# A change to a kernel

A Trainium2 kernel in raw Bass. Each change is traced through the code before it is run; then its result is given, and at the end why.

## The inputs

From the reference program:

~~~python
D_MODEL = 2048
BATCH = 1
SEQ = 512
DEPTH = 1
CONV_WIDTH = D_MODEL // 2
CONV_KERNEL = 31
N_HEADS = 8
HEAD_DIM = D_MODEL // (4 * N_HEADS)
V_DIM = 2 * HEAD_DIM
ATTN_WIDTH = N_HEADS * V_DIM
QK_WIDTH = 2 * N_HEADS * HEAD_DIM
Q_BLOCK = 128
NORM_EPS = 1e-6
SPLITS = (CONV_WIDTH, CONV_WIDTH, CONV_WIDTH, QK_WIDTH, QK_WIDTH, ATTN_WIDTH, ATTN_WIDTH, D_MODEL, D_MODEL)
IN_WIDTH = 3 * CONV_WIDTH + 2 * QK_WIDTH + 2 * ATTN_WIDTH + 2 * D_MODEL
_first_inputs = first_inputs
_narrow_inputs = first_inputs
CTX_LEN = 256
GRID_W = 64
D_MIX = D_MODEL
D_GDN = D_MIX // 2
D_RWKV = D_MIX - D_GDN
GDN_HEAD = 128
GDN_HEADS = D_GDN // GDN_HEAD
RWKV_HEAD = 64
RWKV_HEADS = D_RWKV // RWKV_HEAD
CONV_K = 5
CHUNK = 64
LORA_W = 96
LORA_A = 96
EPS = 1e-6
GN_EPS = 64e-5
GDN_COLS = 4 * D_GDN + 4 * GDN_HEADS
RWKV_SHIFT_COLS = 3 * D_RWKV + 2 * LORA_W + 2 * LORA_A
RWKV_COLS = RWKV_SHIFT_COLS + D_RWKV
IN_COLS = GDN_COLS + RWKV_COLS
_first_inputs_2 = second_inputs
def setup_inputs(seed=0):
    out = dict(first_inputs(seed))
    for name, value in second_inputs(seed + 1).items():
        if name != "x":
            out[name + "_2"] = value
    return out
def setup_inputs(seed=0):
    import zlib
    import numpy as np
    out = dict(_drawn_inputs(seed))
    spreads = {}
    factors = {'gdn_a_log_2': 2.824,
     'gdn_norm_g_2': 2.85,
     'rwkv_k_k_2': 2.701,
     'rwkv_gn_g_2': 2.968,
     'rwkv_gn_b_2': 3.024}
    for name, (base, spread) in spreads.items():
        noise = np.random.default_rng([zlib.crc32(name.encode()), seed]).standard_normal(out[name].shape)
        drawn = base * np.exp(spread * noise) if base else spread * noise
        out[name] = jnp.asarray(drawn.astype(out[name].dtype))
    for name, factor in factors.items():
        out[name] = (out[name] * factor).astype(out[name].dtype)
    return out
~~~

## The kernel

This version passes the check below. Parts that the changes do not touch are left out, as marked.

~~~python
import math
from contextlib import ExitStack
import numpy as np
import concourse.bass as bass
from concourse import mybir
F32 = mybir.dt.float32
F32R = mybir.dt.float32r
ALU = mybir.AluOpType
ACT = mybir.ActivationFunctionType
AX = mybir.AxisListType
P = 128
D = 2048
KT = D // P
T = 512
TT = T // P
TC = 256
TA = T + TC
BANK = 512
# ... lines 19 to 21 left out
CK = 31
# ... lines 23 to 27 left out
C = 64
NCH = TA // C
# ... lines 30 to 32 left out
RH, RD = 16, 64
RP = RH // 2
LW = 96
GW = 1024
GRID = 64
# ... lines 38 to 55 left out
class Stage:
# ... lines 57 to 65 left out
    def sb(self, name, shape, dtype=F32):
        return self.ctx.enter_context(self.nc.sbuf_tensor(f"{self.name}_{name}", shape, dtype))
# ... lines 68 to 72 left out
    def sems(self, name, n):
        return [self.sem(f"{name}{k}") for k in range(n)]
# ... lines 75 to 78 left out
def constants(nc, k):
    with Stage(nc, "const") as st:
        done = st.sem("done")
        with nc.Block() as block:
            @block.gpsimd
            def _(pool):
# ... lines 85 to 89 left out
                link(nc.gpsimd.memset(k.bd64[:], 0.0))
                link(nc.gpsimd.memset(k.bd64[0:64, 0:64], 1.0))
                link(nc.gpsimd.memset(k.bd64[64:P, 64:P], 1.0))
# ... lines 93 to 102 left out
def modulation(nc, vecs, w, mod):
    n = len(vecs)
    blocks = 2 * D // BANK
    with Stage(nc, f"mod{n}") as st:
# ... lines 107 to 113 left out
        w_ready, stored = st.sems("w_ready", 2), st.sems("stored", 2)
        vlink, alink = st.sem("vlink"), st.sem("alink")
        with nc.Block() as block:
# ... lines 117 to 126 left out
            def _(act_e):
# ... lines 128 to 131 left out
                with act_e.Fori(0, blocks // 2) as i:
                    for u in range(2):
                        act_e.wait_ge(ev, 2 * i + u + 3)
                        act_e.dma_start(mod[:, bass.ds(i * (2 * BANK) + u * BANK, BANK)], row[:, u, :]).then_inc(stored[u], 16)
                for u in range(2):
                    act_e.wait_ge(stored[u], 16 * (blocks // 2) + 16)
# ... lines 138 to 151 left out
            def _(dve):
# ... lines 153 to 157 left out
                for u in range(2):
                    dve.sem_inc(stored[u], 16)
                with dve.Fori(0, blocks // 2) as i:
                    link.enter(i, 2)
                    for u in range(2):
                        dve.wait_ge(mm, 2 * i + u + 1)
                        dve.wait_ge(stored[u], 16 * i + 16)
# ... lines 165 to 167 left out
def norm_transpose(nc, k, name, x, norm_g, mod_row, hT, at):
    n = x.shape[0] // P
    with Stage(nc, name) as st:
# ... lines 171 to 178 left out
        loaded, x_in, squared, var, root, normed, tr, ev = (
            st.sem(s) for s in ("loaded", "x_in", "squared", "var", "root", "normed", "tr", "ev"))
        vlink, alink = st.sem("vlink"), st.sem("alink")
        mod, b_ada = mod_row
        with nc.Block() as block:
            @block.sync
            def _(sp):
                sp.dma_start(xs[:], x.rearrange("(t p) d -> p t d", p=P)).then_inc(x_in, 16)
# ... lines 187 to 193 left out
            def _(act_e):
                link = Link(act_e, alink)
                act_e.wait_ge(x_in, 16)
# ... lines 197 to 233 left out
def project(nc, name, hT, w, segments):
    with Stage(nc, name) as st:
# ... lines 236 to 239 left out
        w_ready, w_split = st.sems("w_ready", 2), st.sems("w_split", 2)
        mm, ev, stored = st.sems("mm", 4), st.sems("ev", 4), st.sems("stored", 4)
        high_ok = st.sems("high_ok", 2)
# ... lines 243 to 259 left out
        with nc.Block() as block:
# ... lines 261 to 270 left out
            def _(pe):
                for slot in range(4):
                    pe.sem_inc(mm[slot], 1)
                def multiply(b, u, i, count, used, seg, looped):
                    _, _, nt, width, _, tokens = seg
                    for c in range(nt):
# ... lines 277 to 279 left out
                        for first, end in ((0, T), (T, TA)):
                            if end > tokens:
                                continue
                            for kt in range(KT):
                                for n, (x, y) in enumerate(TERMS):
                                    last = nc.tensor.matmul(ps[0:width, slot, first:end], wb[:, c, x, kt, 0:width], hT[:, y, kt, first:end],
# ... lines 286 to 303 left out
            def _(act_e):
                for slot in range(4):
                    act_e.sem_inc(ev[slot], 1)
                    act_e.sem_inc(stored[slot], 16)
                def evacuate(b, u, i, count, used, seg, looped):
                    _, _, nt, width, rows, n = seg
                    for c in range(nt):
                        slot = 2 * u + c
                        act_e.wait_ge(mm[slot], used[slot] + 2)
                        act_e.wait_ge(stored[slot], 16 * used[slot] + 16)
                        nc.scalar.activation(out[0:width, slot, 0:n], ps[0:width, slot, 0:n], ACT.Copy).then_inc(ev[slot], 1)
                        act_e.wait_ge(ev[slot], used[slot] + 2)
                        act_e.dma_start(rows[bass.ds(b * (nt * width) + c * width, width), 0:n],
                                        out[0:width, slot, 0:n]).then_inc(stored[slot], 16)
                used = walk(act_e, evacuate)
                for slot in range(4):
                    act_e.wait_ge(stored[slot], 16 * used[slot] + 16)
# ... lines 321 to 335 left out
class Projection:
    def __init__(self, nc, st, hT, w):
# ... lines 338 to 341 left out
        self.w_in = st.sems("w_in", 2)
# ... lines 343 to 367 left out
class Conv:
# ... lines 369 to 387 left out
        self.link = Link(dve, self.s["chain"])
# ... lines 389 to 400 left out
    def taps_of(self, dve, proj, i, part):
        link, nc = self.link, self.nc
        acc, u = self.convT[:, i, :], self.up[:, i % 2]
        first, end = (1 + 5 * part if part else 0), min(CK, 6 + 5 * part)
# ... lines 405 to 408 left out
        for j in range(first, end):
# ... lines 410 to 466 left out
class Attention:
    def __init__(self, nc, st, k, lams, subln_g, attnT, room):
# ... lines 469 to 484 left out
        names = ("loaded", "dist_ok", "lam_a", "lam_v", "sc_done", "biased", "exped", "weights", "tr", "tr_out", "v_tr", "v_out",
                 "pv", "o_sq", "ms", "var", "root", "o_out", "chain", "achain", "pchain")
# ... lines 487 to 493 left out
        nc, link = self.nc, Link(pool, self.s["pchain"])
# ... lines 495 to 498 left out
        link(nc.gpsimd.affine_select(out=self.dist[:], in_=self.dist[:], compare_op=ALU.is_ge, fill=-1e30, base=T - P,
                                     pattern=[[-1, 2 * T - P]], channel_multiplier=1))
        pool.sem_inc(self.s["dist_ok"], 1)
    def start_act(self, act_e):
        self.alink = Link(act_e, self.s["achain"])
# ... lines 504 to 508 left out
        link = self.link = Link(dve, self.s["chain"])
# ... lines 510 to 597 left out
        nc, link, sc, stat = self.nc, self.link, self.sc, self.stat
# ... lines 599 to 609 left out
        nc, link, sc = self.nc, self.link, self.sc
# ... lines 611 to 623 left out
        nc, link = self.nc, self.link
# ... lines 625 to 632 left out
class Modulator:
# ... lines 634 to 636 left out
    def __init__(self, nc, st, k, parts):
# ... lines 638 to 645 left out
        names = ("v_in", "v_ok", "v_act", "mm", "sums", "rows", "taken", "chain")
        self.s = {n: st.sem("m_" + n) for n in names}
        self.w_in, self.stored = st.sems("mw_in", 2), st.sem("mstored")
        self.blocks = [(w.rearrange("(g j p) c -> g p j c", p=P, j=self.GROUP), c, mod, rows)
                       for _, w, mod, rows, first, end in parts for c in range(first, end, self.COLS)]
        self.groups = len(self.blocks) * (KT // self.GROUP)
    def load_vectors(self, sp):
        sp.wait_ge(self.s["v_ok"], 2)
        for j, v in enumerate(self.vectors):
            sp.dma_start(self.act[:, :, j], v.rearrange("(k p) -> p k", p=P), allow_slow_non_contiguous=True).then_inc(self.s["v_in"], 16)
# ... lines 656 to 659 left out
        link = Link(dve, self.s["chain"])
# ... lines 661 to 663 left out
    def silu(self, act_e):
        n = len(self.vectors)
        act_e.wait_ge(self.s["v_in"], 16 * n)
# ... lines 667 to 690 left out
    def store(self, act_e, b):
        _, c, mod, rows = self.blocks[b]
        act_e.wait_ge(self.s["sums"], b + 1)
        if b > 0:
            act_e.wait_ge(self.stored, 16 * b)
        self.nc.scalar.activation(self.row[:], self.ps[0:4, 1, :], ACT.Copy).then_inc(self.s["rows"], 1)
        act_e.wait_ge(self.s["rows"], b + 1)
        act_e.dma_start(mod[:, c:c + self.COLS], self.row[rows]).then_inc(self.stored, 16)
    def finish(self, act_e):
        act_e.wait_ge(self.stored, 16 * len(self.blocks))
class Gates:
    def __init__(self, nc, st, p1):
        self.nc, self.p1 = nc, p1
        self.out = st.sb("gout", [P, 2, T])
        self.stored = st.sems("gstored", 2)
    def take(self, act_e, proj, n):
        _, col, g = tile_of(n)
        if g >= 2:
            act_e.wait_ge(self.stored[g % 2], 16 * (g // 2))
        self.nc.scalar.activation(self.out[:, g % 2, :], proj.ps[:, n % 2, :], ACT.Sigmoid).then_inc(proj.ev, 1)
        act_e.wait_ge(proj.ev, n + 1)
        act_e.dma_start(self.p1[col:col + P, :], self.out[:, g % 2, :]).then_inc(self.stored[g % 2], 16)
    def finish(self, act_e):
        for u in range(2):
            act_e.wait_ge(self.stored[u], 16 * 16)
# ... lines 716 to 844 left out
def merge(nc, k, p1, convT, attnT, w_conv_out, w_attn_out, mergedT):
    CT = CW // P
    NB = D // P
    with Stage(nc, "merge") as st:
# ... lines 849 to 855 left out
        w_in, g_in = st.sems("w_in", 2), st.sems("g_in", 2)
# ... lines 857 to 917 left out
def tokens_product(nc, name, actT, w, y):
    NB = D // BANK
    QUARTERS = 4
    KQ = KT // QUARTERS
    with Stage(nc, name) as st:
# ... lines 923 to 927 left out
        ev = st.sems("ev", 2)
        w_in, w_split, mm, done = st.sems("w_in", 2), st.sems("w_split", 2), st.sems("mm", 2), st.sem("done")
# ... lines 930 to 932 left out
        with nc.Block() as block:
# ... lines 934 to 958 left out
            def _(dve):
                link = Link(dve, vlink)
                for b, q, n in parts:
                    if b == 0:
                        ks = slice(q * KQ, (q + 1) * KQ)
                        link(split(nc, link, pair[:, 0, ks], pair[:, 1, ks], actT[:, ks, :]))
# ... lines 965 to 975 left out
def add_gated(nc, name, x, y, gate_mod, gate_bias, g_post, out, final_g):
    with Stage(nc, name) as st:
# ... lines 978 to 983 left out
        x_in, loaded, squared, var, root, ready, stored = (
            st.sem(n) for n in ("x_in", "loaded", "squared", "var", "root", "ready", "stored"))
        vlink, alink = st.sem("vlink"), st.sem("alink")
        g_extra = g_post if g_post is not None else final_g
        with nc.Block() as block:
            @block.sync
            def _(sp):
                sp.dma_start(xs[:], x.rearrange("(t p) d -> p t d", p=P)).then_inc(x_in, 16)
# ... lines 992 to 994 left out
                for t in range(TT):
                    sp.wait_ge(ready, t + 1)
                    sp.dma_start(out[t * P:(t + 1) * P, :], xs[:, t, :]).then_inc(stored, 16)
                sp.wait_ge(stored, 16 * TT)
# ... lines 999 to 1011 left out
            def _(dve):
# ... lines 1013 to 1020 left out
                if g_post is not None:
# ... lines 1022 to 1024 left out
                    dve.wait_ge(x_in, 16)
# ... lines 1026 to 1029 left out
                else:
                    dve.wait_ge(x_in, 16)
# ... lines 1032 to 1041 left out
G_COLS = 2 * G_CH + G_TOK
R_COLS = 8 * C + 1
class Mixer:
    def __init__(self, st):
# ... lines 1046 to 1048 left out
        self.loaded, self.stored, self.chain, self.tick = (st.sem(x) for x in ("mx_in", "mx_st", "mchain", "mtick"))
def mix(nc, pool, m, p2, mu):
    tiles, quarter = SHIFT // P, SHIFT // 4
    link = Link(pool, m.chain)
# ... lines 1053 to 1064 left out
    def shift(tile, pieces, w):
# ... lines 1066 to 1069 left out
        for p, n, q in pieces:
            r = slice(p, p + n)
            gx, gd = (y[r, 0:T].rearrange("p (a b) -> p a b", b=GRID) for y in (m.x, m.dx))
            sub = lambda to, a, b: link(nc.gpsimd.tensor_tensor(to, a, b, ALU.subtract))
            def neg(to, a):
                pool.sem_inc(m.tick, 1)
                link(nc.gpsimd.tensor_scalar(to, a, -1.0, None, ALU.mult))
            if q == 0:
                sub(gd[:, :, 1:], gx[:, :, :-1], gx[:, :, 1:])
                neg(gd[:, :, 0:1], gx[:, :, 0:1])
            elif q == 1:
                sub(gd[:, :, :-1], gx[:, :, 1:], gx[:, :, :-1])
                neg(gd[:, :, GRID - 1:], gx[:, :, GRID - 1:])
            elif q == 2:
                sub(gd[:, 1:], gx[:, :-1], gx[:, 1:])
                neg(gd[:, 0:1], gx[:, 0:1])
            else:
                sub(gd[:, :-1], gx[:, 1:], gx[:, :-1])
                neg(gd[:, T // GRID - 1:], gx[:, T // GRID - 1:])
# ... lines 1089 to 1096 left out
        pool.sem_inc(m.tick, 1)
        link(nc.gpsimd.tensor_scalar(m.dx[:, 0:w], m.dx[:, 0:w], m.m[:, 0:1], None, ALU.mult))
        link(nc.gpsimd.tensor_tensor(m.x[:, 0:w], m.x[:, 0:w], m.dx[:, 0:w], ALU.add))
        pool.sem_inc(m.tick, 1)
        pool.dma_start(rows, m.x[:, 0:w]).then_inc(m.stored, 16)
        pool.wait_ge(m.stored, tile * 16 + 16)
        pool.sem_inc(m.tick, 1)
# ... lines 1104 to 1117 left out
def delta_prep(nc, k, p2, conv_w, a_log, dt_bias, mu, g_scr, systems):
    W = TA + 8
    CO = T + 4
    A = 2 * 32
    with Stage(nc, "gprep") as st:
# ... lines 1123 to 1125 left out
        gx = st.sb("gx", [A, 3, TA])
# ... lines 1127 to 1139 left out
        ob = st.sb("ob", [P, NCH, G_COLS])
        ps_a = st.ps("ps_a", [P, 3 * BANK])
        ps_b = st.ps("ps_b", [P, 3 * BANK])
        ps_c = st.ps("ps_c", [P, 2 * BANK])
        names = ("zeroed", "loaded", "g_tr", "g_x", "g_e", "x_in", "x_free", "conv", "silu", "squared", "sums", "var",
                 "root", "sel_ok", "kq_ok", "bc", "diff", "eg_out", "em_ok", "em_out", "prod", "n_ok", "tok_k",
                 "tok_v", "k_out", "v_out", "ob_ok", "stored")
# ... lines 1147 to 1149 left out
        with nc.Block() as block:
# ... lines 1151 to 1154 left out
            def _(sp):
# ... lines 1156 to 1165 left out
                with sp.Fori(0, GH) as i:
                    sp.wait_ge(s["x_free"], i + 1)
                    for j in range(3):
                        rows = bass.ds(i * P + j * GW, P)
                        sp.dma_start(pad[:, j, 2:2 + T], p2[rows, 0:T]).then_inc(s["x_in"], 16)
                        if j:
                            sp.dma_start(pad[:, j, T + 6:T + 6 + TC], p2[rows, T:TA]).then_inc(s["x_in"], 16)
            @block.scalar
            def _(act_e):
# ... lines 1175 to 1179 left out
                link(nc.scalar.activation(gx[:, 0, :], gx[:, 0, :], ACT.Exp, scale=-1.0))
                act_e.sem_inc(s["g_e"], 1)
                act_e.sem_inc(s["stored"], 48)
                with act_e.Fori(0, GH) as i:
# ... lines 1184 to 1206 left out
                    link(nc.scalar.activation(ob[:, :, G_CH - 1:2 * G_CH:G_CH], total[:], ACT.Exp))
                    act_e.sem_inc(s["em_out"], 1)
                    act_e.wait_ge(s["tok_v"], i + 1)
                    link(nc.scalar.activation(ob[:, :, 2 * G_CH + C:2 * G_CH + C + GD], ps_a[:].rearrange("p (c v) -> p c v", v=GD), ACT.Copy))
                    act_e.sem_inc(s["v_out"], 1)
                    act_e.wait_ge(s["ob_ok"], i + 1)
                    act_e.dma_start(g_scr[:, bass.ds(i, 1)].rearrange("c h p x -> p (c h) x"), ob[:]).then_inc(s["stored"], 16)
                    for d in range(2):
                        rows = systems[d, 0:NCH * GH, :].rearrange("(c h) (s t) -> h s c t", h=GH, t=C)
                        act_e.dma_start(rows[bass.ds(i, 1)].rearrange("h s c t -> (h s) c t"),
                                     nb[64 * d:64 * d + 64]).then_inc(s["stored"], 16)
                link.leave(GH)
                act_e.wait_ge(s["stored"], 48 * GH + 48)
            @block.vector
            def _(dve):
# ... lines 1222 to 1227 left out
                x, (e, y, acc) = gT[0:A, :], (gx[:, n, :] for n in range(3))
# ... lines 1229 to 1245 left out
                for d in range(2):
# ... lines 1247 to 1253 left out
                    before = gx[rows, 0, 0:NCH * RUNS].rearrange("p (c b) -> p c b", b=RUNS)
# ... lines 1255 to 1273 left out
                with dve.Fori(0, GH) as i:
# ... lines 1275 to 1281 left out
                    dve.wait_ge(s["x_in"], 80 * i + 80)
# ... lines 1283 to 1304 left out
                    link(nc.vector.tensor_scalar(inv[:, 1, :], ps_b[:, 0:TA], EPS, float(GD), ALU.add, ALU.mult))
# ... lines 1306 to 1313 left out
                    dve.wait_ge(s["stored"], 48 * i + 48)
                    link(nc.vector.tensor_scalar(ob[:, :, G_COLS - 1:G_COLS], over(b_h, 1), 1.0, None, ALU.mult))
# ... lines 1316 to 1318 left out
                    prod = ps_b[:].rearrange("p (c j t) -> p c j t", j=2, t=C)
                    link(nc.vector.tensor_tensor(em[:], em[:], gmask(1), ALU.mult))
                    link(nc.vector.tensor_tensor(ob[:, :, 2 * G_CH:2 * G_CH + C], prod[:, :, 1, :], em[:], ALU.mult))
# ... lines 1322 to 1326 left out
                    link(nc.vector.tensor_tensor(ob[:, :, 2 * G_CH + C + GD:2 * G_CH + C + 2 * GD], ps_a[:].rearrange("p (c v) -> p c v", v=GD),
# ... lines 1328 to 1330 left out
                    for d in range(2):
                        link(nc.vector.tensor_tensor(ob[:, :, G_CH * d:G_CH * d + 2 * C].rearrange("p c (j t) -> p c j t", t=C), kq[:],
# ... lines 1333 to 1337 left out
            def _(pe):
# ... lines 1339 to 1348 left out
                with pe.Fori(0, GH) as i:
# ... lines 1350 to 1358 left out
                    for j, ps in enumerate((ps_a, ps_b)):
# ... lines 1360 to 1364 left out
                    for c in range(NCH):
                        for d in range(2):
                            last = nc.tensor.matmul(ps_b[64 * d:64 * d + 64, c * P:(c + 1) * P], kq[:, c, 0, :],
# ... lines 1368 to 1382 left out
class Solver:
    def __init__(self, st, name, room=None):
# ... lines 1385 to 1387 left out
        self.n_in, self.y_out, self.chain, self.tick = (
            st.sem(name + x) for x in ("n_in", "y_out", "chain", "tick"))
        self.rows = self.n[:, 0:C * C]
def invert(eng, ops, link, m, d):
# ... lines 1392 to 1395 left out
        a, after = (slice(j, HC), slice(0, j)) if d else (slice(0, j + 1), slice(j + 1, HC))
# ... lines 1397 to 1401 left out
    eng.sem_inc(m.tick, 1)
# ... lines 1403 to 1409 left out
def solve(nc, pool, link, m, systems, batch, d, before):
# ... lines 1411 to 1414 left out
    pool.sem_inc(m.tick, 1)
    pool.dma_start(rows, m.rows).then_inc(m.y_out, 16)
    pool.wait_ge(m.y_out, before * 16 + 16)
    pool.sem_inc(m.tick, 1)
# ... lines 1419 to 1424 left out
def head_output(nc, k, name, p2, z_row, oT, gain, offset, bonus, slots, yT, at):
    tiles = GW // P
    rwkv = bonus is not None
    norm = k.bd64 if rwkv else k.ones
    width = RD if rwkv else GD
    eps = GN_EPS if rwkv else EPS
    with Stage(nc, name) as st:
# ... lines 1432 to 1441 left out
        with nc.Block() as block:
            @block.sync
            def _(sp):
                by_tile = lambda x: x.rearrange("(t p) n -> p t n", p=P)
                sp.dma_start(z[:], by_tile(p2[z_row:z_row + GW, 0:T])).then_inc(loaded, 16)
                if rwkv:
                    sp.dma_start(bo[:], by_tile(bonus)).then_inc(loaded, 16)
# ... lines 1449 to 1452 left out
            @block.tensor
            def _(pe):
                if rwkv:
                    for t in range(tiles):
                        last = nc.tensor.matmul(ps[:, t, :], norm[:], oT[:, t, :], start=True, stop=True)
                else:
                    pe.wait_ge(folded, 1)
                    for c, slot in enumerate(slots):
                        for t in range(tiles):
                            last = nc.tensor.matmul(ps[:, t, c * C:(c + 1) * C], slot[:, t * P:(t + 1) * P], fold[:], start=True, stop=True)
                last.then_inc(sums, 1)
                pe.wait_ge(squared, 1)
                for t in range(tiles):
                    last = nc.tensor.matmul(ps[:, t, :], norm[:], sq[:, t, :], start=True, stop=True)
                last.then_inc(sums, 1)
            @block.scalar
            def _(act_e):
                link = Link(act_e, alink)
                act_e.wait_ge(loaded, 16 * loads)
                link(nc.scalar.activation(z[:], z[:], ACT.Silu))
                act_e.sem_inc(z_act, 1)
                act_e.wait_ge(centred, 1)
                link(nc.scalar.activation(sq[:], oT[:], ACT.Square))
                act_e.sem_inc(squared, 1)
                act_e.wait_ge(var, 1)
                link(nc.scalar.activation(sq[:], sq[:], ACT.Sqrt))
                act_e.sem_inc(root, 1)
            @block.vector
            def _(dve):
                link = Link(dve, vlink)
                if rwkv:
                    dve.wait_ge(sums, 1)
                    link(nc.vector.scalar_tensor_tensor(oT[:], ps[:], -1.0 / width, oT[:], ALU.mult, ALU.add))
                else:
                    link(nc.vector.tensor_tensor(fold[:], k.ident[:, 0:C], k.ident[:, C:P], ALU.add))
                    dve.sem_inc(folded, 1)
                    dve.wait_ge(sums, 1)
                    link(nc.vector.tensor_copy(oT[:], ps[:]))
                dve.sem_inc(centred, 1)
                dve.wait_ge(sums, 2)
                link(nc.vector.tensor_scalar(sq[:], ps[:], 1.0 / width, eps, ALU.mult, ALU.add))
                dve.sem_inc(var, 1)
                dve.wait_ge(root, 1)
                link(nc.vector.reciprocal(sq[:], sq[:]))
                link(nc.vector.tensor_tensor(oT[:], oT[:], sq[:], ALU.mult))
                dve.wait_ge(z_act, 1)
                for t in range(tiles):
                    if rwkv:
                        link(nc.vector.tensor_scalar(oT[:, t, :], oT[:, t, :], vec[:, 0, t:t + 1], vec[:, 1, t:t + 1], ALU.mult, ALU.add))
                    else:
                        link(nc.vector.tensor_scalar(oT[:, t, :], oT[:, t, :], vec[:, 0, 0:1], None, ALU.mult))
                if rwkv:
                    link(nc.vector.tensor_tensor(oT[:], oT[:], bo[:], ALU.add))
                link(nc.vector.tensor_tensor(yT[:, at:at + tiles, :], oT[:], z[:], ALU.mult))
class RwkvPrep:
    N, M_RB, M_K, AR, TOK = 0, C, 2 * C, 4 * C, 6 * C
    def __init__(self, nc, st, k, p2, w0, w_up, a0, a_up, k_k, k_a, r_k, r_scr, v_scr, bonus, systems):
        self.nc, self.k, self.p2, self.r_scr, self.v_scr, self.bonus_out, self.systems = nc, k, p2, r_scr, v_scr, bonus, systems
        self.ups, self.vectors = (w_up, a_up), (w0[0], w0[1], a0[0], a0[1], k_k, k_a, r_k)
        tiles = GW // P
        self.up = st.sb("up", [LW, 3, 2, 2, P])
        self.low = st.sb("low", [LW, 2, 2, TA])
        self.vec = st.sb("vec", [P, 7, tiles])
        self.reset = st.sb("reset", [P, TA])
        self.r_in = st.sb("r_in", [P, 3, T])
        self.k_in, self.v_in = (st.sb(n, [P, 3, TA]) for n in ("k_in", "v_in"))
        self.kk = st.sb("kk", [P, 2, TA])
        self.sw, self.g, self.bT, self.kT = (st.sb(n, [P, 2, TA]) for n in ("sw", "g", "bT", "kT"))
# ... lines 1521 to 1527 stand in the diff
        self.ps_m = st.ps("ps_m", [P, 3 * BANK])
# ... lines 1529 to 1537 stand in the diff
        return self.vec[:, j, i:i + 1]
    def load_all(self, sp):
        for d in range(2):
            for j, row in enumerate((OFF_R + 3 * GW, OFF_R + 3 * GW + 2 * LW)):
                sp.dma_start(self.low[:, j, d, :], self.p2[row + d * LW:row + (d + 1) * LW, :]).then_inc(self.s["loaded"], 16)
        for j, v in enumerate(self.vectors):
            sp.dma_start(self.vec[:, j, :], v.rearrange("(t p) -> p t", p=P), allow_slow_non_contiguous=True).then_inc(self.s["loaded"], 16)
    def load(self, sp, i):
        u = i % 3
        if i >= 3:
            sp.wait_ge(self.s["x_free"], i - 2)
        rows = lambda at: slice(at + i * P, at + (i + 1) * P)
        sp.dma_start(self.r_in[:, u], self.p2[rows(OFF_R), 0:T]).then_inc(self.x_in[u], 16)
        sp.dma_start(self.k_in[:, u], self.p2[rows(OFF_R + GW), :]).then_inc(self.x_in[u], 16)
        sp.dma_start(self.v_in[:, u], self.p2[rows(OFF_R + 2 * GW), :]).then_inc(self.x_in[u], 16)
        for d in range(2):
            for j, w in enumerate(self.ups):
                sp.dma_start(self.up[:, u, j, d, :], w[d][:, rows(0)]).then_inc(self.x_in[u], 16)
    def start(self, dve):
        nc = self.nc
        link = self.link = Link(dve, self.s["vchain"])
        link(nc.vector.memset(self.reset[:], 1.0))
        link(nc.vector.memset(self.reset[:, 0:TA:C], 0.0))
        for d in range(2):
            link(nc.vector.memset(self.ob[d][:, T // C:NCH, self.AR + C:self.AR + 2 * C], 0.0))
        dve.wait_ge(self.s["loaded"], 16 * 11)
    def start_act(self, act_e):
        self.alink = Link(act_e, self.s["achain"])
        act_e.wait_ge(self.s["loaded"], 16 * 11)
        self.alink(self.nc.scalar.activation(self.low[:, 0], self.low[:, 0], ACT.Tanh))
        act_e.sem_inc(self.s["low_ok"], 1)
    def tt(self, out, x, y, op=ALU.mult):
        return self.link(self.nc.vector.tensor_tensor(out, x, y, op))
    def scale_keys(self, dve, i):
        dve.wait_ge(self.x_in[i % 3], 112 * (i // 3) + 112)
        self.link(self.nc.vector.tensor_scalar(self.kk[:, i % 2], self.k_in[:, i % 3], self.column(4, i), None, ALU.mult))
        dve.sem_inc(self.s["t1"], 1)
    def square(self, act_e, i):
        act_e.wait_ge(self.s["t1"], i + 1)
        self.alink(self.nc.scalar.activation(self.ex[:, i % 2, 0, 0, :], self.kk[:, i % 2], ACT.Square))
        act_e.sem_inc(self.s["squared"], 1)
    def variance(self, dve, i):
        dve.wait_ge(self.s["norms"], i + 1)
        self.link(self.nc.vector.tensor_scalar(self.ex[:, i % 2, 0, 1, :], self.ps_n[:, 0:TA], EPS, None, ALU.add))
        dve.sem_inc(self.s["var"], 1)
    def root(self, act_e, i):
        act_e.wait_ge(self.s["var"], i + 1)
        self.alink(self.nc.scalar.activation(self.ex[:, i % 2, 0, 1, :], self.ex[:, i % 2, 0, 1, :], ACT.Sqrt))
        act_e.sem_inc(self.s["root"], 1)
    def normalise(self, dve, i):
        dve.wait_ge(self.s["root"], i + 1)
        inverse = self.ex[:, i % 2, 0, 1, :]
        self.link(self.nc.vector.reciprocal(inverse, inverse))
        self.tt(self.kk[:, i % 2], self.kk[:, i % 2], inverse)
    def decay_gate(self, act_e, i, d):
        act_e.wait_ge(self.s["zw"], 2 * i + d + 1)
        self.alink(self.nc.scalar.activation(self.sw[:, d], self.ps_n[:, 0:TA], ACT.Sigmoid, bias=self.column(d, i)))
        act_e.sem_inc(self.s["w_out"], 1)
    def rate_gate(self, act_e, i, d):
        act_e.wait_ge(self.s["za"], 2 * i + d + 1)
        if i >= 2:
            act_e.wait_ge(self.s["ops_ok"], 2 * (i - 1))
        self.alink(self.nc.scalar.activation(self.rate[:, i % 2, d], self.ps_n[:, 0:TA], ACT.Sigmoid, bias=self.column(2 + d, i)))
        act_e.sem_inc(self.s["a_out"], 1)
    def add_up(self, dve, i, d):
        gd, gxd, swd, chunks = self.g[:, d], self.gx[:, i % 2, d], self.sw[:, d], self.chunks
        dve.wait_ge(self.s["w_out"], 2 * i + d + 1)
        self.link(self.nc.vector.tensor_scalar(swd, swd, -math.exp(-0.5), None, ALU.mult))
        self.link(self.nc.vector.tensor_tensor_scan(gd, self.reset[:], swd, 0.0, ALU.mult, ALU.add))
        if d == 0:
            self.tt(gxd, gd, swd, ALU.subtract)
        else:
            whole = chunks(gd)[:, :, C - 1:C].to_broadcast([P, NCH, C])
            self.tt(chunks(gxd), whole, chunks(gd), ALU.subtract)
            self.tt(gd, gxd, swd, ALU.add)
        dve.sem_inc(self.s["g_ok"], 1)
    def exponentials(self, act_e, i, d):
        act_e.wait_ge(self.s["g_ok"], 2 * i + d + 1)
        gx, ex = self.gx[:, i % 2, d], self.ex[:, i % 2, d]
        self.alink(self.nc.scalar.activation(gx, gx, ACT.Exp))
        self.alink(self.nc.scalar.activation(ex[:, 0, :], self.g[:, d], ACT.Exp))
        self.alink(self.nc.scalar.activation(ex[:, 1, :], self.g[:, d], ACT.Exp, scale=-1.0))
# ... lines 1620 to 1649 stand in the diff
        mask = self.k.mask[:, d].rearrange("p j t -> p (j t)").unsqueeze(1).to_broadcast([P, NCH, P])
        self.tt(self.ob[d][:, :, col:col + P], self.ps_m[:].rearrange("p (c x) -> p c x", x=P), mask)
# ... lines 1652 to 1658 stand in the diff
        self.nc.tensor.matmul(self.ps_n[:, 0:BANK], lhs, rhs[:, 0:BANK], start=True, stop=True)
        self.nc.tensor.matmul(self.ps_n[:, BANK:TA], lhs, rhs[:, BANK:TA], start=True, stop=True).then_inc(self.s[sem], 1)
    def products(self, pe, sem, lhs, rhs, ps, width):
        pe.sem_inc(self.s["tick"], 1)
        for c in range(NCH):
            for h in range(2):
                r = slice(64 * h, 64 * h + 64)
                last = self.nc.tensor.matmul(ps[r, c * width:(c + 1) * width], lhs[r, c * C:(c + 1) * C], rhs(r, c), start=True, stop=True)
        last.then_inc(self.s[sem], 1)
    def unit(self, r, c):
        return self.k.ident[r, r]
    def norms(self, pe, i):
        pe.wait_ge(self.s["squared"], i + 1)
        if i > 0:
            pe.wait_ge(self.s["a_out"], 2 * i)
        self.product(self.k.bd64[:], self.ex[:, i % 2, 0, 0, :], "norms")
    def decay_product(self, pe, i, d):
        if d == 0:
            pe.wait_ge(self.s["var"], i + 1)
        else:
            pe.wait_ge(self.s["a_out"], 2 * i + 1)
        self.product(self.up[:, i % 3, 0, d, :], self.low[:, 0, d, :], "zw")
    def rate_product(self, pe, i, d):
        pe.wait_ge(self.s["w_out"], 2 * i + d + 1)
        self.product(self.up[:, i % 3, 1, d, :], self.low[:, 1, d, :], "za")
    def turn_values(self, pe, i):
        if i > 0:
            pe.wait_ge(self.s["k_out"], 2 * i)
        self.products(pe, "tokv", self.v_in[:, i % 3], self.unit, self.ps_t, C)
    def matrix(self, pe, i, d, name):
        n = 4 * i + 2 * d + (name == "mk")
        pe.wait_ge(self.s["ops_ok"], 2 * i + d + 1)
        if n > 0:
            pe.wait_ge(self.s["m_out"], n)
        self.products(pe, name, self.bT[:, d] if name == "mb" else self.kT[:, d],
                      lambda r, c: self.ob[d][r, c, self.AR:self.AR + P], self.ps_m, P)
    def turn_b(self, pe, i, d):
        if d == 0:
            pe.wait_ge(self.s["v_out"], i + 1)
        else:
            pe.wait_ge(self.s["k_out"], 2 * i + 1)
        self.products(pe, "tokb", self.bT[:, d], self.unit, self.ps_t, C)
    def turn_k(self, pe, i, d):
        pe.wait_ge(self.s["b_out"], 2 * i + d + 1)
        self.products(pe, "tokk", self.kT[:, d], self.unit, self.ps_t, C)
# ... lines 1704 to 1710 stand in the diff
            act_e.wait_ge(self.s["v_st"], 16 * i)
        self.alink(self.nc.scalar.activation(self.vt[:], self.chunks(self.ps_t[:, 0:TA]), ACT.Copy))
        act_e.sem_inc(self.s["v_out"], 1)
        act_e.dma_start(self.v_scr[:, :, i:i + 1].rearrange("c p q v -> p (c q) v"), self.vt[:]).then_inc(self.s["v_st"], 16)
    def tokens_out(self, act_e, i, d, name):
        col = self.TOK if name == "tokb" else self.TOK + C
        act_e.wait_ge(self.s[name], 2 * i + d + 1)
        self.alink(self.nc.scalar.activation(self.ob[d][:, :, col:col + C], self.chunks(self.ps_t[:, 0:TA]), ACT.Copy))
        act_e.sem_inc(self.s["b_out" if name == "tokb" else "k_out"], 1)
    def store(self, act_e, i, d):
        act_e.wait_ge(self.s["m_out"], 4 * i + 2 * d + 2)
        for h in range(2):
            rows = self.systems[d, NCH * GH:SYS, :].rearrange("(q h c) (s t) -> (q h) s c t", c=NCH, h=2, t=C)
            act_e.dma_start(rows[2 * i + h:2 * i + h + 1].rearrange("q s c t -> (q s) c t"),
                            self.ob[d][64 * h:64 * h + 64, :, 0:C]).then_inc(self.stored[d], 16)
# ... lines 1726 to 1737 stand in the diff
        solver = Solver(st, "s")
        with nc.Block() as block:
            @block.gpsimd
            def _(pool):
                link = Link(pool, solver.chain)
                for n, (batch, d) in enumerate(((0, 0), (0, 1), (1, 0), (1, 1))):
                    if batch == 1:
                        pool.wait_ge(m.stored[d], 48 * RP // 2)
                    solve(nc, pool, link, solver, systems, batch, d, n)
            @block.sync
            def _(sp):
                m.load_all(sp)
                for i in range(RP):
                    m.load(sp, i)
            @block.tensor
            def _(pe):
                pe.wait_ge(m.s["low_ok"], 1)
                for i in range(-1, RP):
                    if i + 1 < RP:
                        m.norms(pe, i + 1)
                    if i >= 0:
                        m.turn_values(pe, i)
                        m.matrix(pe, i, 0, "mb")
                    if i + 1 < RP:
                        m.decay_product(pe, i + 1, 0)
                    if i >= 0:
                        m.turn_b(pe, i, 0)
                    if i + 1 < RP:
                        m.rate_product(pe, i + 1, 0)
                    if i >= 0:
                        m.turn_k(pe, i, 0)
                        m.matrix(pe, i, 0, "mk")
                    if i + 1 < RP:
                        m.decay_product(pe, i + 1, 1)
                    if i >= 0:
                        m.matrix(pe, i, 1, "mb")
# ... lines 1774 to 1783 stand in the diff
                for i in range(-1, RP):
                    if i + 1 < RP:
                        m.square(act_e, i + 1)
                    if i >= 0:
                        m.values_out(act_e, i)
                    if i + 1 < RP:
                        m.root(act_e, i + 1)
                        m.decay_gate(act_e, i + 1, 0)
                    if i >= 0:
                        m.tokens_out(act_e, i, 0, "tokb")
                    if i + 1 < RP:
                        m.rate_gate(act_e, i + 1, 0)
                    if i >= 0:
                        m.tokens_out(act_e, i, 0, "tokk")
                    if i + 1 < RP:
                        m.decay_gate(act_e, i + 1, 1)
                        m.rate_gate(act_e, i + 1, 1)
# ... lines 1801 to 1811 stand in the diff
            @block.vector
            def _(dve):
                m.start(dve)
                for i in range(-1, RP):
                    if i + 1 < RP:
                        m.scale_keys(dve, i + 1)
                    if i >= 0:
                        m.operands(dve, i, 0)
                    if i + 1 < RP:
                        m.variance(dve, i + 1)
                    if i >= 0:
                        m.operands(dve, i, 1)
                        m.mask(dve, i, 0, "mb")
                    if i + 1 < RP:
                        m.normalise(dve, i + 1)
                    if i >= 0:
                        m.mask(dve, i, 0, "mk")
                    if i + 1 < RP:
                        m.add_up(dve, i + 1, 0)
                    if i >= 0:
                        m.mask(dve, i, 1, "mb")
                    if i + 1 < RP:
                        m.add_up(dve, i + 1, 1)
                    if i >= 0:
                        m.mask(dve, i, 1, "mk")
                        m.add_bonus(dve, i)
class DeltaScan:
    H = GH // 2
    def __init__(self, nc, st, g_scr, systems, slots):
        self.nc, self.g_scr, self.systems, self.slots = nc, g_scr, systems, slots
        self.chan = st.sb("gchan", [P, 2, 2, GH, G_CH])
        self.tok = st.sb("gtok", [P, 2, GH, G_TOK])
        self.inv = st.sb("ginv", [P, 3, GH, C])
        self.mid = st.sb("gmid", [P, GH, HC])
        self.state = st.sb("gstate", [P, 2, 2, self.H, GD])
        self.y = st.sb("gy", [P, 2, self.H, GD])
        self.work = [st.ps(f"gwork{g}", [P, BANK]) for g in range(2)]
        self.far, self.po = st.ps("gfar", [P, BANK]), st.ps("go", [P, BANK])
        self.px = st.ps("gpx", [P, GH, HC])
        names = ("free", "ks_ok", "y_ok", "vn_ok", "v_ok", "o_ok", "st_ok", "s_out", "init", "mid_ps", "mid_ok", "off_ps",
                 "inv_ok", "zeroed", "o_out")
        self.s = {n: st.sem("g" + n) for n in names}
        self.loaded, self.inv_in = st.sems("gloaded", 2), st.sems("ginv_in", 3)
        self.vlink = st.sem("gvlink")
    def load(self, sp, k):
        u = k % 2
        if k >= 2:
            sp.wait_ge(self.s["free"], k - 1)
        for d in range(2):
            r = slice(64 * d, 64 * d + 64)
            rows = self.g_scr[STEPS[k][d]].rearrange("h p x -> p h x")
            sp.dma_start(self.chan[:, u, d], rows[:, :, G_CH * d:G_CH * (d + 1)]).then_inc(self.loaded[u], 16)
            sp.dma_start(self.tok[r, u], rows[r, :, 2 * G_CH:G_COLS]).then_inc(self.loaded[u], 16)
    def load_inverse(self, sp, k):
        if k >= 3:
            sp.wait_ge(self.s["vn_ok"], 2 * (k - 2))
        for d in range(2):
            mats = self.systems[d, 0:NCH * GH, :].rearrange("(c h) (s t) -> c s h t", h=GH, t=C)
            sp.dma_start(self.inv[64 * d:64 * d + 64, k % 3], mats[STEPS[k][d]]).then_inc(self.inv_in[k % 3], 16)
    def middle(self, pe, k):
        pe.wait_ge(self.inv_in[k % 3], 32 * (k // 3) + 32)
        if k > 0:
            pe.wait_ge(self.s["inv_ok"], 2 * k)
        for h in range(GH):
            for d in range(2):
                own, other, off, diag = quarter(d, d)
                last = self.nc.tensor.matmul(self.px[own, h, :], self.inv[other, k % 3, h, diag], self.inv[other, k % 3, h, off],
                                             start=True, stop=True)
        last.then_inc(self.s["mid_ps"], 1)
# ... lines 1881 to 1955 left out
        self.link = Link(dve, self.vlink)
# ... lines 1957 to 1983 left out
        nc, u, H, link, state = self.nc, k % 2, self.H, self.link, self.state
# ... lines 1985 to 1995 left out
class RwkvScan:
    M_RB, M_AK, M_RK, A_, R_, B_, K_ = (n * C for n in range(7))
    def __init__(self, nc, st, r_scr, v_scr, systems, oT):
        self.nc, self.r_scr, self.v_scr, self.systems, self.oT = nc, r_scr, v_scr, systems, oT
        self.ops = st.sb("rops", [P, 2, 2, RP, R_COLS - C])
        self.val = st.sb("rval", [P, 2, 2, RP, C])
        self.inv = st.sb("rinv", [P, 3, 2, RP, C])
        self.mid = st.sb("rmid", [P, RP, HC])
        self.state = st.sb("rstate", [P, 2, RP, RD])
        self.y = st.sb("ry", [P, 2, RP, RD])
        self.work = [st.ps(f"rwork{d}", [P, BANK]) for d in range(2)]
        self.po = st.ps("ro", [P, BANK])
        self.px = self.po[:, 0:RP * HC].rearrange("p (q t) -> p q t", t=HC)
# ... lines 2009 to 2011 left out
        self.loaded, self.inv_in = st.sems("rloaded", 2), st.sems("rinv_in", 3)
# ... lines 2013 to 2028 left out
    def middle(self, pe, k):
# ... lines 2030 to 2034 left out
        for q in range(RP):
# ... lines 2036 to 2041 left out
    def offdiagonal(self, pe, k):
        pe.wait_ge(self.s["mid_ok"], k + 1)
        for q in range(RP):
# ... lines 2045 to 2050 left out
    def heads(self, bank, terms):
        for q in range(RP):
# ... lines 2053 to 2110 left out
        self.link = Link(dve, self.vlink)
# ... lines 2112 to 2115 left out
    def update(self, dve, k, d):
        nc, u, link, state, oT = self.nc, k % 2, self.link, self.state, self.oT
# ... lines 2118 to 2126 left out
        decay = self.ops[:, u, d, :, R_COLS - C - 1:R_COLS - C].to_broadcast([P, RP, RD])
# ... lines 2128 to 2230 left out
def program(nc, a, out):
    dram = lambda name, shape: nc.dram_tensor(name, shape, F32).ap()
# ... lines 2233 to 2238 left out
    r_scr = dram("r_scr", (NCH, 2, P, RP, R_COLS - C))
    v_scr = dram("v_scr", (NCH, P, RP, C))
    bonus = dram("bonus", (GW, T))
    systems = dram("systems", (2, SYS, C * C))
    with Stage(nc, "all") as st:
        k = Constants()
        k.ident, k.ones, k.bd64 = (st.sb(n, [P, P]) for n in ("ident", "ones", "bd64"))
# ... lines 2246 to 2271 left out
        rwkv_prep(nc, k, p2, a["rwkv_w0_2"][0], a["rwkv_w_up_2"][0], a["rwkv_a0_2"][0], a["rwkv_a_up_2"][0], a["rwkv_k_k_2"][0],
                  a["rwkv_k_a_2"][0], a["rwkv_r_k_2"][0].rearrange("h d -> (h d)"), r_scr, v_scr, bonus, systems)
        with Stage(nc, "b2y") as s1:
# ... lines 2275 to 2281 left out
            head_output(nc, k, "rout", p2, OFF_R + SHIFT, rT, a["rwkv_gn_g_2"][0], a["rwkv_gn_b_2"][0], bonus, None, y2T, GH)
# ... lines 2283 to 2306 left out
~~~

## The check

Each version is built for the chip and then run in the instruction-level simulator with its race detector on. The run must end, and the outputs must be finite and agree with the reference within bounds. A version can fail by a data race, a semaphore race, a deadlock, NaN or inf, wrong values, a read of memory that it has not written, or a refusal by the build. The simulator fills memory that was never written with NaN and refuses most reads of bytes that still belong to an earlier tile. The race detector takes semaphore waits and drains, with what follows from them, as order. Queue order serves between TensorE's matmuls and transposes, except in the row-tile case below; on another engine it does not order a compute instruction's write after an earlier compute instruction's read, whatever the distance. It also counts as data races, when nothing orders them, two engines on one PSUM bank and 32-partition quadrant, reads included; two matmuls from different row tiles of one tiling mode into one bank and quadrant; and two Pool instructions in which different Q7 cores both read or both write the same 16 partitions, the cores being counted from each operand's start partition. A wait on an engine's compute instruction covers its earlier compute instructions. Most reads of SBUF or PSUM bytes last written under another tensor's name are refused, padding included.

## Change 1, to the kernel above

~~~diff
--- before.py
+++ after.py
@@ -1521,7 +1521,7 @@
         self.rate, self.gx = (st.sb(n, [P, 2, 2, TA]) for n in ("rate", "gx"))
         self.ex = st.sb("ex", [P, 2, 2, 2, TA])
         self.kd = st.sb("kd", [P, TA])
-        self.ks = st.sb("ks", [P, T])
+        self.ks = st.sb("ks", [P, 2, T])
         self.vt = st.sb("vt", [P, NCH, C])
         self.ob = [st.sb(f"ob{d}", [P, NCH, R_COLS]) for d in range(2)]
         self.ps_n, self.ps_t = (st.ps(n, [P, 2 * BANK]) for n in ("ps_n", "ps_t"))
@@ -1529,9 +1529,9 @@
         self.ps_b = st.ps("ps_b", [P, BANK])
         names = ("loaded", "low_ok", "x_free", "t1", "squared", "norms", "var", "root", "zw", "za", "w_out", "a_out",
                  "g_ok", "exped", "ops_ok", "mb", "mk", "m_out", "tokb", "tokk", "tokv", "b_out", "k_out", "v_out",
-                 "v_st", "bon_st", "bon_ps", "bon_ok", "vchain", "achain", "tick")
+                 "v_st", "bon_ps", "bon_ok", "vchain", "achain", "tick")
         self.s = {n: st.sem(n) for n in names}
-        self.x_in, self.stored = st.sems("x_in", 3), st.sems("stored", 2)
+        self.x_in, self.stored, self.bonus_st = st.sems("x_in", 3), st.sems("stored", 2), st.sems("bonus_st", 2)
     def chunks(self, x):
         return x.rearrange("p (c t) -> p c t", t=C)
     def column(self, j, i):
@@ -1620,30 +1620,31 @@
         act_e.sem_inc(self.s["exped"], 1)
     def operands(self, dve, i, d):
         u, ob, chunks, tt = i % 2, self.ob[d], self.chunks, self.tt
-        kd, bT, kT, ks = self.kd[:], self.bT[:, d], self.kT[:, d], self.ks[:]
+        kd, bT, kT, ks = self.kd[:], self.bT[:, d], self.kT[:, d], self.ks[:, u]
         ex, rate, kk = self.ex[:, u, d], self.rate[:, u, d], self.kk[:, u]
         dve.wait_ge(self.s["a_out"], 2 * i + d + 1)
         self.link(self.nc.vector.tensor_scalar(kd, rate, -1.0, self.column(5, i), ALU.add, ALU.mult))
         self.link(self.nc.vector.scalar_tensor_tensor(kd, kd, 1.0, self.k_in[:, i % 3], ALU.add, ALU.mult))
+        if d == 1 and i > 0:
+            dve.wait_ge(self.s["tokk"], 2 * i)
         tt(bT, kk, rate)
-        if i > 0:
-            dve.wait_ge(self.stored[d], 48 * i)
         dve.wait_ge(self.s["exped"], 2 * i + d + 1)
-        tt(ob[:, :, self.AR:self.AR + C], chunks(kk), chunks(self.gx[:, u, d]))
-        tt(ob[:, 0:T // C, self.AR + C:self.AR + 2 * C], chunks(self.r_in[:, i % 3]), chunks(ex[:, 0, 0:T]))
         tt(bT, bT, ex[:, 1, :])
         tt(kT, kd, ex[:, 1, :])
-        end = C - 1 if d == 0 else 0
-        self.link(self.nc.vector.tensor_copy(ob[:, :, R_COLS - 1:R_COLS], chunks(ex[:, 0, :])[:, :, end:end + 1]))
         if d == 0:
-            dve.sem_inc(self.s["ops_ok"], 1)
-            if i > 0:
-                dve.wait_ge(self.s["bon_st"], 16 * i)
+            if i > 1:
+                dve.wait_ge(self.bonus_st[u], 16 * (i // 2))
             self.link(self.nc.vector.tensor_copy(ks, kd[:, 0:T]))
         else:
             tt(ks, ks, kd[:, 0:T], ALU.add)
             self.link(self.nc.vector.scalar_tensor_tensor(ks, ks, self.column(6, i), self.r_in[:, i % 3], ALU.mult, ALU.mult))
-            dve.sem_inc(self.s["ops_ok"], 1)
+        if i > 0:
+            dve.wait_ge(self.stored[d], 48 * i)
+        tt(ob[:, :, self.AR:self.AR + C], chunks(kk), chunks(self.gx[:, u, d]))
+        tt(ob[:, 0:T // C, self.AR + C:self.AR + 2 * C], chunks(self.r_in[:, i % 3]), chunks(ex[:, 0, 0:T]))
+        end = C - 1 if d == 0 else 0
+        self.link(self.nc.vector.tensor_copy(ob[:, :, R_COLS - 1:R_COLS], chunks(ex[:, 0, :])[:, :, end:end + 1]))
+        dve.sem_inc(self.s["ops_ok"], 1)
     def mask(self, dve, i, d, name):
         col = self.N if name == "mb" else self.M_K
         dve.wait_ge(self.s[name], 2 * i + d + 1)
@@ -1652,7 +1653,7 @@
         dve.sem_inc(self.s["m_out"], 1)
     def add_bonus(self, dve, i):
         dve.wait_ge(self.s["bon_ps"], i + 1)
-        self.tt(self.ks[:], self.ps_b[:], self.v_in[:, i % 3, 0:T])
+        self.tt(self.ks[:, i % 2], self.ps_b[:], self.v_in[:, i % 3, 0:T])
         dve.sem_inc(self.s["bon_ok"], 1)
         dve.sem_inc(self.s["x_free"], 1)
     def product(self, lhs, rhs, sem):
@@ -1704,7 +1705,7 @@
     def bonus(self, pe, i):
         if i > 0:
             pe.wait_ge(self.s["bon_ok"], i)
-        self.nc.tensor.matmul(self.ps_b[:], self.k.bd64[:], self.ks[:], start=True, stop=True).then_inc(self.s["bon_ps"], 1)
+        self.nc.tensor.matmul(self.ps_b[:], self.k.bd64[:], self.ks[:, i % 2], start=True, stop=True).then_inc(self.s["bon_ps"], 1)
     def values_out(self, act_e, i):
         act_e.wait_ge(self.s["tokv"], i + 1)
         if i > 0:
@@ -1726,12 +1727,12 @@
         act_e.dma_start(self.r_scr[:, d, :, i:i + 1].rearrange("c p q x -> p (c q) x"), self.ob[d][:, :, C:R_COLS]).then_inc(self.stored[d], 16)
     def store_bonus(self, act_e, i):
         act_e.wait_ge(self.s["bon_ok"], i + 1)
-        act_e.dma_start(self.bonus_out[i * P:(i + 1) * P, :], self.ks[:]).then_inc(self.s["bon_st"], 16)
+        act_e.dma_start(self.bonus_out[i * P:(i + 1) * P, :], self.ks[:, i % 2]).then_inc(self.bonus_st[i % 2], 16)
     def finish(self, act_e):
         for d in range(2):
             act_e.wait_ge(self.stored[d], 48 * RP)
-        for name in ("v_st", "bon_st"):
-            act_e.wait_ge(self.s[name], 16 * RP)
+            act_e.wait_ge(self.bonus_st[d], 16 * RP // 2)
+        act_e.wait_ge(self.s["v_st"], 16 * RP)
 def rwkv_prep(nc, k, p2, w0, w_up, a0, a_up, k_k, k_a, r_k, r_scr, v_scr, bonus, systems):
     with Stage(nc, "rprep") as st:
         m = RwkvPrep(nc, st, k, p2, w0, w_up, a0, a_up, k_k, k_a, r_k, r_scr, v_scr, bonus, systems)
@@ -1774,10 +1775,10 @@
                     if i + 1 < RP:
                         m.rate_product(pe, i + 1, 1)
                     if i >= 0:
+                        m.bonus(pe, i)
+                        m.matrix(pe, i, 1, "mk")
                         m.turn_b(pe, i, 1)
                         m.turn_k(pe, i, 1)
-                        m.bonus(pe, i)
-                        m.matrix(pe, i, 1, "mk")
             @block.scalar
             def _(act_e):
                 m.start_act(act_e)
@@ -1801,11 +1802,11 @@
                         m.exponentials(act_e, i + 1, 0)
                     if i >= 0:
                         m.store(act_e, i, 0)
-                        m.tokens_out(act_e, i, 1, "tokb")
-                        m.tokens_out(act_e, i, 1, "tokk")
                     if i + 1 < RP:
                         m.exponentials(act_e, i + 1, 1)
                     if i >= 0:
+                        m.tokens_out(act_e, i, 1, "tokb")
+                        m.tokens_out(act_e, i, 1, "tokk")
                         m.store(act_e, i, 1)
                         m.store_bonus(act_e, i)
                 m.finish(act_e)
~~~

### Trace

1. The hunks in order.
   - `ks` grows from `[P, T]` to `[P, 2, T]`.
   - `bon_st` gives way to two semaphores, `bonus_st[0..1]`.
   - `operands` takes `ks[:, u]`. It gains a wait on `tokk`, moves the `stored[d]` wait and the three `ob` writes to the end, and increments `ops_ok` once, last.
   - `add_bonus`, `bonus` and `store_bonus` use `ks[:, i % 2]`.
   - `finish` waits on both `bonus_st`.
   - On the tensor queue, `bonus(i)` and `matrix(i,1,"mk")` move ahead of `turn_b(i,1)` and `turn_k(i,1)`.
   - On the scalar queue, `exponentials(i+1,1)` moves ahead of both `tokens_out(i,1,..)`.

2. Does `ks` still fit? It grows by 2048 bytes per partition. The printed `RwkvPrep` tensors sum as follows:
   - up 6144, low 12288, vec 224, reset 3072, r_in 6144, k_in and v_in 18432, kk 6144: 52448.
   - sw, g, bT, kT 24576; rate and gx 24576; ex 24576; kd 3072; ks 4096; vt 3072: 136416.
   - ob, 2 x 12 x 513 x 4 = 49248: 185664.
   
   `Solver` holds at least `C * C` floats, 16384, giving 202048. The three `[P, P]` constants add 1536, giving 203584. The Trainium skill's SBUF page puts the usable amount at about 208 KiB, so about 9,200 bytes remain for the unprinted solver scratch and masks. The complete total cannot be formed, since the `Solver` tensor lines and some constants are left out. The printed part shows no overflow, and a small risk stays.

3. New semaphores. One name goes and two come, so the net is +1. Names, three `x_in`, two `stored`, two `bonus_st` and four solver semaphores make about 41, plus whatever other stages hold; the skill gives 256 per core. PSUM is unchanged: 2 + 2 + 3 + 1 = 8 banks.

4. `bT[:, 0]` and `kT[:, 0]`: can `operands(i,0)` overwrite them while the tensor engine reads? The old `stored[0]` wait no longer precedes `tt(bT, bT, ex[:, 1, :])` and `tt(kT, kd, ex[:, 1, :])`. The readers are `matrix(i-1,0,*)`, `turn_b(i-1,0)` and `turn_k(i-1,0)`. The vector engine has already passed `mask(i-1,1,"mk")`, which waits `mk >= 2*(i-1)+2`. That increment comes from `matrix(i-1,1,"mk")`, later in the tensor queue than all four readers, and a wait on it covers earlier ones. This closes.

5. `bT[:, 1]` and `kT[:, 1]`: `turn_b(i-1,1)` and `turn_k(i-1,1)` now follow that matrix, so `mk` does not cover them. The new line `dve.wait_ge(self.s["tokk"], 2 * i)` stands before `tt(bT, kk, rate)` and `tt(kT, ...)`. `turn_k` increments once per (i, d): at i=1 the count needed is 2, made by `turn_k(0,1)`; at i=7 it is 14, made by `turn_k(6,1)`. The count is right, and `turn_b` precedes `turn_k`. At i=0 there is no earlier reader.

6. `ks` slots.
   - i=0 and i=1 write slots 0 and 1 with no wait and no earlier user.
   - i=2 waits `bonus_st[0] >= 16`, the store of i=0; i=3 waits `bonus_st[1] >= 16`, the store of i=1; i=7 waits 48 on slot 1, after stores 1, 3 and 5.
   - The matmul reading slot u at i-2 was covered by `bon_ps >= i-1` in `add_bonus(i-2)`.
   - `store_bonus(i)` waits `bon_ok >= i+1`, which follows the vector engine's wait for the slot's previous store. Thus no two transfers on one `bonus_st` are in flight, the case the skill's DMA page warns about.
   - `finish` asks 16 * 8 // 2 = 64 of each, four stores each.

7. Does `bonus(i)` see the finished `ks`? It waits only on `bon_ok`. Before it in the queue, `matrix(i,1,"mb")` waits `ops_ok >= 2*i+2`. That increment now ends `operands(i,1)`, after the linked `ks` product. `ps_b` is guarded by `bon_ok >= i`, so the read by `add_bonus(i-1)` is over. The operand `ks[:, i % 2]` is 128 partitions by 512 floats, one bank of output: legal.

8. `ob[d]`: are its old stores complete before it is rewritten? The vector writes follow `stored[d] >= 48*i`, three transfers per trip. The scalar writes in `tokens_out(i,d,..)` need `tokb`, whose product follows `matrix(i,d,"mb")`, which waits on `ops_ok`, which follows the `stored` wait. Closed for both d. `store(i,1)` still follows both token copies on its own queue, and `m_out >= 4*i+4` covers the masks and operand columns. `stored[d]` cannot run past 48*i early, as `store(i,d)` needs later masks.

9. Scalar reorder. `exponentials(i+1,1)` writes `gx` and `ex` in slot (i+1)%2, last read by `operands(i-1,1)`. It waits `g_ok >= 2*(i+1)+2`, made by `add_up(i+1,1)`, which runs later on the vector queue. `g[:, 1]` is rewritten by `add_up(i+1,1)` only after `operands(i,1)` has waited `exped >= 2*i+2`. Both close. The later `rate_gate` waits `ops_ok >= 2*(i-1)`, which still means both operands of i-2 are done.

10. `x_free` is raised after `add_bonus(i)`, now possibly before `turn_b(i,1)`. Those products read `bT`, `kT` and the identity, not an x slot. `turn_values(i)` reads `v_in[:, i % 3]` before `bonus(i)`, and the `up` slot's products ran a trip earlier. The early release is harmless.

11. Deadlock, middle trip i=3.
    - Scalar waits in `exponentials(4,1)` for `add_up(4,1)`. That follows `mask(3,1,"mb")`, hence `matrix(3,1,"mb")`, which needs `m_out >= 14` from `mask(3,0,"mk")`. `add_up(4,1)` also needs `w_out >= 10` from the earlier `decay_gate(4,1)`. None depends on the moved token copies.
    - Tensor goes on: `bonus(3)` needs `bon_ok >= 3`, past; `matrix(3,1,"mk")` needs `m_out >= 15`; `turn_b(3,1)` needs `k_out >= 7` from `tokens_out(3,0,"tokk")`, earlier on scalar. `turn_k(3,1)` needs `b_out >= 8`, supplied after the exponentials.
    - Vector at `operands(4,1)` needs `tokk >= 8`, which is `turn_k(3,1)`; that chain does not need trip 4's vector work. `stored[1] >= 192` needs `m_out >= 16`, already made.
    - First trip i=-1 runs only the i+1 parts; last trip i=7 runs only the i parts, whose waits the same chain meets.

12. `ps_t` between products: `turn_values(i)` waits `k_out >= 2*i`, the last copy of i-1, so moving `turn_k(i-1,1)` to the end loses nothing. The `ps_m` waits on `m_out` are unchanged. `kd`, one buffer, is written and read only on the linked vector chain.

13. Values: the moved `ob` writes read the same `kk`, `gx`, `r_in` and `ex`, none rewritten in between; `ks` gets kd of d=0, then adds d=1 in the same slot. The riskiest new access is the rewrite of `bT[:, 1]`, closed by the `tokk` wait of `2 * i`. No ordering fault remains; unprinted space is the residual doubt. The forecast is a pass.

Verdict before the run: it passes the check (chance of passing: 88 in 100).

### Result

The version passed the check. It also gave the right result on a Trainium2 chip.

## Why change 1 passed

A near version failed with a semaphore race:

~~~text
SemaphoreRace: Activation (I-18447) increments semaphore 125:rprep_bon_st from 16 to 32 and is not ordered after DVE (I-19108)'s wait for it >= 16, which can be met by Activation (I-18373) (incremented it to 16) and also by this update: on hardware the wait may pass after either.
~~~

From that version to this one:

~~~diff
--- before.py
+++ after.py
@@ -1530,7 +1530,7 @@
         names = ("loaded", "low_ok", "x_free", "t1", "squared", "norms", "var", "root", "zw", "za", "w_out", "a_out",
                  "g_ok", "exped", "ops_ok", "mb", "mk", "m_out", "tokb", "tokk", "tokv", "b_out", "k_out", "v_out",
-                 "v_st", "bon_st", "bon_ps", "bon_ok", "vchain", "achain", "tick")
+                 "v_st", "bon_ps", "bon_ok", "vchain", "achain", "tick")
         self.s = {n: st.sem(n) for n in names}
-        self.x_in, self.stored = st.sems("x_in", 3), st.sems("stored", 2)
+        self.x_in, self.stored, self.bonus_st = st.sems("x_in", 3), st.sems("stored", 2), st.sems("bonus_st", 2)
     def chunks(self, x):
         return x.rearrange("p (c t) -> p c t", t=C)
@@ -1634,5 +1634,5 @@
         if d == 0:
             if i > 1:
-                dve.wait_ge(self.s["bon_st"], 16 * (i - 1))
+                dve.wait_ge(self.bonus_st[u], 16 * (i // 2))
             self.link(self.nc.vector.tensor_copy(ks, kd[:, 0:T]))
         else:
@@ -1728,10 +1728,10 @@
     def store_bonus(self, act_e, i):
         act_e.wait_ge(self.s["bon_ok"], i + 1)
-        act_e.dma_start(self.bonus_out[i * P:(i + 1) * P, :], self.ks[:, i % 2]).then_inc(self.s["bon_st"], 16)
+        act_e.dma_start(self.bonus_out[i * P:(i + 1) * P, :], self.ks[:, i % 2]).then_inc(self.bonus_st[i % 2], 16)
     def finish(self, act_e):
         for d in range(2):
             act_e.wait_ge(self.stored[d], 48 * RP)
-        for name in ("v_st", "bon_st"):
-            act_e.wait_ge(self.s[name], 16 * RP)
+            act_e.wait_ge(self.bonus_st[d], 16 * RP // 2)
+        act_e.wait_ge(self.s["v_st"], 16 * RP)
 def rwkv_prep(nc, k, p2, w0, w_up, a0, a_up, k_k, k_a, r_k, r_scr, v_scr, bonus, systems):
     with Stage(nc, "rprep") as st:
~~~

The weakest place is the reuse of a `ks` slot. `operands(2,0)` overwrites slot 0, which `store_bonus(0)` may still be reading.

In the near version both slots' stores incremented `bon_st`, and the wait at i=2 was `16 * (i - 1)`, i.e. 16. `store_bonus(1)` needs only `bon_ok >= 2`, which the vector engine raises in `add_bonus(1)`, before that wait. So the stores of trips 0 and 1 could both be in flight, with increments to 16 and 32 on one semaphore. The message says this: Activation I-18447 raises it from 16 to 32, unordered after DVE I-19108's wait for 16, which I-18373 could also meet.

The rule is in the message and, for the chip, in the Trainium skill's DMA page: two DMAs in flight on one semaphore can fill a count before the first has landed; the page's cure is one semaphore per in-flight slot.

Now the wait is `dve.wait_ge(self.bonus_st[u], 16 * (i // 2))` and the store increments `self.bonus_st[i % 2]`. The next increment of `bonus_st[0]` is `store_bonus(2)`. It needs `bon_ok >= 3`, which the vector engine raises only after passing its wait for 16. `finish` asks 64 of each, four stores per slot. The near version on a chip is not run.

The trace in hindsight. The forecast was right. Step 6 decided it: it shows that no two transfers on one `bonus_st` are in flight, which is the near version's fault. Step 13 names the rewrite of `bT[:, 1]` as the riskiest access, closed by the `tokk` wait. By the printed queues that wait is needed only at i=7: on earlier trips `variance(i+1)`, before `operands(i,1)`, already waits for `norms(i+1)`, which follows `turn_k(i-1,1)` on the tensor queue. No run shown tests its absence.

The recounted figures agree: 203584 bytes, 41 semaphores, 8 banks, the waits 48 and 64, and the i=3 chain. Step 2 rested on left-out `Solver` lines and constants; the pass settles that the space fits.

To carry over. When a buffer stored by DMA is doubled so that two stores can be in flight, check that each slot has its own completion semaphore, and that the next increment on it can come only after the wait that guards the slot's reuse, or after the increments that this wait counts.
